# A change to a kernel

A Trainium2 kernel in raw Bass. Each change is traced through the code before it is run; then its result is given, and at the end why.

## The inputs

From the reference program:

~~~python
D_MODEL = 1024
BATCH = 1
SEQ = 256
DEPTH = 2
CHUNK = 64
N_MIXERS = 2
D_FF = 2816
PLE_DIM = 256
S5_GROUP = 16
S5_GROUPS = D_MODEL // S5_GROUP
S5_STATE = 64
SB_HEAD_DIM = 64
SB_HEADS = D_MODEL // SB_HEAD_DIM
Q_BLOCK = 128
N_A = (DEPTH + 1) // 2
N_B = DEPTH // 2
EPS = 1e-6
DT_MIN = 1e-3
DT_MAX = 1e-1
kernel_name = 'hybrid_s5_stickbreaking_macaron'
_drawn_inputs = setup_inputs
def setup_inputs(seed: int = 0) -> dict:
    key = jax.random.key(seed)
    ks = jax.random.split(key, 32)
    f32 = jnp.float32
    nrm = lambda k, shape, s: jax.random.normal(k, shape, f32) * s
    gain = lambda k, shape: 1.0 + 0.02 * jax.random.normal(k, shape, f32)
    d_in = D_MODEL ** -0.5
    a_im0 = math.pi * jnp.arange(S5_STATE, dtype=f32)
    return {
        'x': jax.random.normal(ks[0], (BATCH, SEQ, D_MODEL), f32),
        'p': jax.random.normal(ks[1], (DEPTH, BATCH, SEQ, PLE_DIM), f32),
        'ffn1_norm': gain(ks[2], (DEPTH, D_MODEL)),
        'ffn1_w1': nrm(ks[3], (DEPTH, D_MODEL, D_FF), d_in),
        'ffn1_w3': nrm(ks[4], (DEPTH, D_MODEL, D_FF), d_in),
        'ffn1_w2': nrm(ks[5], (DEPTH, D_FF, D_MODEL), D_FF ** -0.5),
        'mix_norm': gain(ks[6], (DEPTH, D_MODEL)),
        'ffn2_norm': gain(ks[7], (DEPTH, D_MODEL)),
        'ffn2_w1': nrm(ks[8], (DEPTH, D_MODEL, D_FF), d_in),
        'ffn2_w3': nrm(ks[9], (DEPTH, D_MODEL, D_FF), d_in),
        'ffn2_w2': nrm(ks[10], (DEPTH, D_FF, D_MODEL), D_FF ** -0.5),
        'ple_norm': gain(ks[11], (DEPTH, D_MODEL)),
        'ple_proj': nrm(ks[12], (DEPTH, PLE_DIM, D_MODEL), PLE_DIM ** -0.5),
        'ple_gate': nrm(ks[13], (DEPTH, D_MODEL, D_MODEL), d_in),
        's5_w_in': nrm(ks[14], (N_A, D_MODEL, D_MODEL), d_in),
        's5_a_re': -0.5 + 0.01 * jax.random.normal(ks[15], (N_A, S5_GROUPS, S5_STATE), f32),
        's5_a_im': a_im0 + 0.01 * jax.random.normal(ks[16], (N_A, S5_GROUPS, S5_STATE), f32),
        's5_log_dt': jax.random.uniform(ks[17], (N_A, S5_GROUPS), f32,
                                        math.log(DT_MIN), math.log(DT_MAX)),
        's5_b_re': nrm(ks[18], (N_A, S5_GROUPS, S5_STATE, S5_GROUP), (2 * S5_GROUP) ** -0.5),
        's5_b_im': nrm(ks[19], (N_A, S5_GROUPS, S5_STATE, S5_GROUP), (2 * S5_GROUP) ** -0.5),
        's5_c_re': nrm(ks[20], (N_A, S5_GROUPS, S5_GROUP, S5_STATE), S5_STATE ** -0.5),
        's5_c_im': nrm(ks[21], (N_A, S5_GROUPS, S5_GROUP, S5_STATE), S5_STATE ** -0.5),
        's5_d': jax.random.normal(ks[22], (N_A, D_MODEL), f32),
        's5_w_glu': nrm(ks[23], (N_A, D_MODEL, 2 * D_MODEL), d_in),
        'sb_w_qkv': nrm(ks[24], (N_B, D_MODEL, 3 * D_MODEL), d_in),
        'sb_w_o': nrm(ks[25], (N_B, D_MODEL, D_MODEL), d_in),
        'final_norm': gain(ks[26], (D_MODEL,)),
    }
def setup_inputs(seed=0):
    import zlib
    import numpy as np
    out = dict(_drawn_inputs(seed))
    spreads = {}
    factors = {'ffn1_norm': 5.244,
     'mix_norm': 12.838,
     'ffn2_norm': 6.251,
     'ple_norm': 64.0,
     's5_a_re': 64.0,
     's5_b_re': 3.119,
     's5_b_im': 3.188,
     's5_c_re': 3.149,
     's5_c_im': 3.158,
     'final_norm': 7.837}
    for name, (base, spread) in spreads.items():
        noise = np.random.default_rng([zlib.crc32(name.encode()), seed]).standard_normal(out[name].shape)
        drawn = base * np.exp(spread * noise) if base else spread * noise
        out[name] = __import__('jax').numpy.asarray(drawn.astype(out[name].dtype))
    for name, factor in factors.items():
        out[name] = (out[name] * factor).astype(out[name].dtype)
    return out
~~~

## The kernel

This version passes the check below. Parts that the changes do not touch are left out, as marked.

~~~python
from contextlib import ExitStack
import concourse.bass as bass
from concourse import mybir
F32 = mybir.dt.float32
F32R = mybir.dt.float32r
BF16 = mybir.dt.bfloat16
ALU = mybir.AluOpType
ACT = mybir.ActivationFunctionType
P = 128
EPS = 1e-6
HALF = [0, 0, 1, 0, 1, 0, 1, 0, 1, 0]
TURN = 6.28125, 0.0019354820251464844, -1.7484556e-07
# ... lines 13 to 15 left out
        self.kind, self.layer = kind, layer
        self.v = index
        self.n0 = first_chunk
# ... lines 19 to 24 left out
KINDS = [("ffn1", 0), ("s5", 0), ("ffn2", 0), ("ple", 0), ("ffn1", 1), ("attn", 1), ("ffn2", 1), ("ple", 1), ("final", 1)]
# ... lines 26 to 28 left out
    for index, (kind, layer) in enumerate(kinds):
# ... lines 30 to 35 left out
def hybrid_trunk(nc, x, p, ffn1_norm, ffn1_w1, ffn1_w3, ffn1_w2, mix_norm, ffn2_norm, ffn2_w1, ffn2_w3, ffn2_w2,
                 ple_norm, ple_proj, ple_gate, s5_w_in, s5_a_re, s5_a_im, s5_log_dt, s5_b_re, s5_b_im,
                 s5_c_re, s5_c_im, s5_d, s5_w_glu, sb_w_qkv, sb_w_o, final_norm, out, kinds=KINDS):
    _, T, D = x.shape
    DFF = ffn1_w1.shape[2]
    KD = D // P
    TB = T // P
    NG = DFF // 256
    NB = KD // 2
    RING = 3
    stages, n_chunks = plan(kinds)
    NH, DH = 16, 64
    SCALE = DH ** -0.5
    MASKED = -1e30
    H, S = s5_b_re.shape[3], s5_b_re.shape[2]
    NQ = D // (2 * H)
    TAU, NC = 4, T // 4
# ... lines 53 to 58 left out
    with ExitStack() as ctx:
        top = [-(-nc.sbuf_base // 32) * 32]
        spot = {}
        def sb(name, shape, dt=F32, at=None):
            size = 2 if dt == BF16 else 4
            for d in shape[1:]:
                size *= d
            if at is None:
                at = top[0]
                top[0] += -(-size // 32) * 32
            spot[name] = at
            return nc.alloc_sbuf_tensor_at(name, shape, dt, offset=at)
        def sem(name):
            return ctx.enter_context(nc.semaphore(name))
        raw = sb("raw", [P, RING, 1024])
        w_hi = sb("w_hi", [P, RING, 1024], F32R)
        w_lo = sb("w_lo", [P, RING, 1024], F32R)
        xT = sb("xT", [P, KD, T])
        gain = sb("gain", [P, 9 * KD])
        zeros_b = sb("zeros_b", [P, P], BF16)
        mean_sq = sb("mean_sq", [P, TB])
        r_col = sb("r_col", [P, TB])
        minus_half = sb("minus_half", [P, TB])
        half_pi = sb("half_pi", [P, 1])
        op_both = sb("op_both", [P, 2, KD, 2, T], F32R)
        op_hi, op_lo = op_both[:, :, :, 0, :], op_both[:, :, :, 1, :]
        squares = sb("squares", [P, 2, 2, T])
        square_sum = sb("square_sum", [P, 2, T])
        r_diag = sb("r_diag", [P, TB, P])
        r_row = sb("r_row", [P, T])
        gain_rows = sb("gain_rows", [9 * KD, P])
        a_n = sb("a_n", [P, 2, T])
        b_n = sb("b_n", [P, 2, T])
        silu = sb("silu", [P, 2, T])
# ... lines 93 to 95 left out
        rows_in = sb("rows_in", [P, TB, D], at=spot["g_hi"])
# ... lines 97 to 99 left out
        p_hi = sb("p_hi", [P, 2, T], F32R)
        p_lo = sb("p_lo", [P, 2, T], F32R)
# ... lines 102 to 104 left out
        ident = sb("ident", [P, P])
        ones = sb("ones", [P, P])
        half_1 = spot["op_both"] + 2 * KD * T * 4, spot["op_both"] + 3 * KD * T * 4
# ... lines 108 to 110 left out
        z_ops = sb("z_ops", [P, 2, NB, 4, T], F32R, at=spot["w_in_state"])
        turn = sb("turn", [P, 2, NQ, NC])
        turn_cos, turn_sin = turn[:, 0], turn[:, 1]
# ... lines 114 to 120 stand in the diff
        c_rows = sb("c_rows", [P, KD, 2, S], at=half_1[1])
        tmp = sb("tmp", [P, 2, NQ * 32], at=spot["decay"])
        small = sb("small", [P, 32, NQ], at=spot["p_hi"])
        scratch = sb("scratch", [P, 2, 512], at=spot["p_hi"])
# ... lines 125 to 127 left out
        kT = sb("kT", [P, KD, T], at=mixer)
        qT = sb("qT", [P, KD, T], at=mixer + 4 * KD * T)
        val = sb("val", [P, TB, D], at=mixer + 8 * KD * T)
        HW = T + P
# ... lines 132 to 137 stand in the diff
        bank = [ctx.enter_context(nc.psum_tensor(f"bank{b}", [P, 2, T], F32)) for b in range(2)]
        stat = ctx.enter_context(nc.psum_tensor("stat", [P, 512], F32))
        misc = ctx.enter_context(nc.psum_tensor("misc", [P, 512], F32))
        raw_landed = [sem(f"raw_landed{s}") for s in range(RING)]
        hi_done, lo_done, pe_done = sem("hi_done"), sem("lo_done"), sem("pe_done")
# ... lines 143 to 150 left out
        gate_taken, gate_ready, gated = sem("gate_taken"), sem("gate_ready"), sem("gated")
# ... lines 152 to 169 left out
        dve_step = sem("dve_step")
        scanned, state_re, state_im = sem("scanned"), sem("state_re"), sem("state_im")
# ... lines 172 to 178 stand in the diff
        drop_hi_done, drop_lo_done = sem("drop_hi_done"), sem("drop_lo_done")
        exponent_done, att_done, o_done = sem("exponent_done"), sem("att_done"), sem("o_done")
# ... lines 181 to 184 left out
        x_new = sem("x_new")
        op_hi_done, op_lo_done = sem("op_hi_done"), sem("op_lo_done")
        squared = sem("squared")
        squares_used = sem("squares_used")
        sum_ready = sem("sum_ready")
        sum_col = sem("sum_col")
        mean_ready = sem("mean_ready")
        r_ready = sem("r_ready")
        diag_ready = sem("diag_ready")
        r_spread = sem("r_spread")
        r_row_ready = sem("r_row_ready")
        a_taken, b_taken = sem("a_taken"), sem("b_taken")
# ... lines 197 to 206 stand in the diff
        def a_chunk(w, half, col):
            return w[half * 512:(half + 1) * 512, col].rearrange("(k p) c -> p k c", p=P)
        def slot_a(buf, n):
            return buf[:, n % RING, :].rearrange("p (k c) -> p k c", k=4)
        GATE, OUT = 0, 1
# ... lines 212 to 247 left out
        def operand(u, k):
            if u in z_set:
                return [z_ops[:, i, k // 2, k % 2, :] for i in range(2)]
            return op_hi[:, HALF[u], k, :], op_lo[:, HALF[u], k, :]
# ... lines 252 to 258 stand in the diff
        Z_BANKS = len(z_bank)
        o_bank = acc[2][:, 0, :]
        block = ctx.enter_context(nc.Block())
        @block.sync
        def _(sp):
            def load(n, slot, src, shape_k):
                if not isinstance(n, int) or n >= RING:
                    sp.wait_ge(lo_done, n - (RING - 1))
                dst = raw[:, slot, :]
                if shape_k:
                    dst = raw[:, slot, 0:src.shape[1] * src.shape[2]].rearrange("p (k c) -> p k c", k=src.shape[1])
                sp.dma_start(dst, src).then_inc(raw_landed[slot], 16)
            def load_s5_parameters():
                sp.dma_start(s5_rows[:, 0, :], s5_a_re[0].rearrange("(q e) p -> q (e p)", e=2)).then_inc(s5_landed, 16)
                sp.dma_start(s5_rows[:, 1, :], s5_a_im[0].rearrange("(q e) p -> q (e p)", e=2)).then_inc(s5_landed, 16)
# ... lines 274 to 277 left out
            def load_b(i):
                src = (s5_b_re, s5_b_im)[i][0].rearrange("(q e) p h -> (e p) q h", e=2)
# ... lines 280 to 307 left out
            def load_ffn_in_two(st):
# ... lines 309 to 314 left out
                for j in range(NB):
                    for c in range(6):
                        src = w2[512 * c:min(512 * c + 512, DFF), 256 * j:256 * j + 256].rearrange("(k p) c -> p k c", p=P)
                        load(n, n % RING, src, True)
                        n += 1
# ... lines 320 to 328 stand in the diff
                for j in range(NB):
                    load_group(st.n0 + 2 * j, s5_w_in[0], 256 * j)
                for i, (which, j, half) in enumerate(GLU):
                    n, col = st.n0 + 8 + i, (D if which == GATE else 0) + 256 * j
                    load(n, n % RING, a_chunk(s5_w_glu[0], half, slice(col, col + 256)), True)
            def load_attn(st):
                w = sb_w_qkv[0]
                for i in range(8):
                    n, half, kk = st.n0 + i, i // 4, i % 4
                    src = w[256 * kk:256 * kk + 256, 2 * D + 512 * half:2 * D + 512 * half + 512]
                    load(n, n % RING, src.rearrange("(k p) c -> p k c", p=P), True)
# ... lines 340 to 345 stand in the diff
            for tb in range(TB):
                sp.dma_start(rows_in[:, tb, :], x[0, tb * P:(tb + 1) * P, :]).then_inc(rows_landed, 16)
            for st, nxt in zip(stages, stages[1:] + [None]):
                if nxt is not None and nxt.kind == "ple":
                    if any(o.kind == "s5" for o in stages):
                        sp.wait_ge(block_skip, 2)
                    if nxt.q:
                        sp.wait_ge(p_turned, nxt.q)
                    sp.dma_start(p_rows[:, :, :],
                                 p[nxt.layer, 0].rearrange("(b p) c -> p b c", p=P)).then_inc(p_landed, 16)
                if st.kind[:3] == "ffn":
                    (load_ffn_in_two if st.v else load_ffn)(st)
# ... lines 358 to 373 stand in the diff
            pool.memset(ident[:, :], 0.0).then_inc(ident_zeroed, 1)
            pool.memset(ones[:, :], 1.0).then_inc(consts_ready, 1)
            pool.memset(minus_half[:, :], -0.5).then_inc(consts_ready, 1)
# ... lines 377 to 381 left out
            def norm(v):
                pool.wait_ge(mean_ready, v + 1)
                pool.tensor_tensor(r_col[:, :], mean_sq[:, :], minus_half[:, :], ALU.pow).then_inc(r_ready, 1)
# ... lines 385 to 515 left out
            tt(sm(31), ident[:, 0:32], ident[:, 32:64], ALU.add)
            tt(sm(31), sm(31), ident[:, 64:96], ALU.add)
            tt(sm(31), sm(31), ident[:, 96:128], ALU.add)
# ... lines 519 to 524 stand in the diff
                if st.kind == "attn":
                    attention()
        @block.scalar
        def _(act):
# ... lines 529 to 533 left out
            def split_hi(n, slot, uses, width=1024):
                act.wait_ge(raw_landed[slot], uses * 16)
                if not isinstance(n, int) or n >= RING:
                    act.wait_ge(pe_done, n - (RING - 1))
                act.activation(w_hi[:, slot, 0:width], raw[:, slot, 0:width], ACT.Copy).then_inc(hi_done, 1)
            def split(n, width=1024):
                if n < n_chunks:
                    split_hi(n, n % RING, n // RING + 1, width)
            def high_parts(v, u, b):
                act.wait_ge(x_new, 4 * v + b + 1)
                for k in (2 * b, 2 * b + 1):
                    act.activation(op_hi[:, HALF[u], k, :], xT[:, k, :], ACT.Copy,
                                   scale=gain_col(stages[v], k)).then_inc(op_hi_done, 1)
# ... lines 547 to 551 left out
            def prep(v, u, banks=range(NB)):
                for b in banks:
                    if u is not None:
                        high_parts(v, u, b)
                    square(v, b)
# ... lines 557 to 589 left out
                def group(g):
                    n = g * 6 + (n0 - 2)
                    part(n, 2, g)
                    do_g_hi(g - 1, 0)
                    part(n, 3, g)
                    part(n, 4, g)
                    if nxt.kind == "s5" and isinstance(g, int) and g == 1:
                        c_take(1)
                    part(n, 5, g)
                    do_silu(g)
                    part(n, 6, g)
                    if not isinstance(g, int) or g < NG - 1:
                        part(n, 7, g)
# ... lines 603 to 650 left out
            def p_high(q):
                act.wait_ge(p_turned, q + 1)
                act.activation(p_hi[:, :, :], misc[:, :].rearrange("p (k t) -> p k t", k=2), ACT.Copy)\
                    .then_inc(p_hi_done, 1)
            def ple(st, nxt):
# ... lines 656 to 663 stand in the diff
                    act.activation(silu[:, :, :], a_n[:, :, :], ACT.Sigmoid).then_inc(gate_ready, 1)
                    if j < NB - 1:
                        split(st.n0 + 6 + 2 * j)
# ... lines 667 to 685 stand in the diff
                               dt_rows[:, :].unsqueeze(2).broadcast_to([NQ, 2, S]), ACT.Copy).then_inc(rows_spread, 1)
            def s5_take():
                act.wait_ge(s5_turned, 1)
                act.activation(small[:, 2, :], misc[:, P + NQ * 2:P + NQ * 3], ACT.Exp).then_inc(small_ready, 1)
                act.activation(small[:, 0:2, :].rearrange("p i q -> p (i q)"), misc[:, P:P + 2 * NQ], ACT.Copy)\
                    .then_inc(small_ready, 1)
                act.activation(small[:, 3, 0:KD], misc[:, P + NQ * 3:P + NQ * 3 + KD], ACT.Copy).then_inc(small_ready, 1)
            def c_take(b):
                act.wait_ge(c_turned, b + 1)
                for i in range(2):
                    for e in range(2):
                        dst, src = c_half(b, i, e)
# ... lines 698 to 862 left out
            act.activation(gain[:, KD:9 * KD], misc[:, KD:9 * KD], ACT.Copy).then_inc(gain_ready, 1)
# ... lines 864 to 871 left out
            for st, nxt in zip(stages, stages[1:] + [None]):
# ... lines 873 to 875 left out
                    s5(st, nxt)
                if st.kind == "ple":
# ... lines 878 to 890 stand in the diff
                dve.wait_ge(hi_done, n + 1)
                dve.tensor_tensor(w_lo[:, slot, 0:width], raw[:, slot, 0:width], w_hi[:, slot, 0:width].bitcast(F32),
                                  ALU.subtract).then_inc(lo_done, 1)
            def split(n, width=1024):
                if n < n_chunks:
                    split_lo(n, n % RING, width)
            def op_low(v, u, b):
                if u is None:
                    return
                for k in (2 * b, 2 * b + 1):
                    dve.wait_ge(op_hi_done, KD * u + k + 1)
                    dve.scalar_tensor_tensor(out=op_lo[:, HALF[u], k, :], in0=xT[:, k, :],
                                             scalar=gain_col(stages[v], k),
                                             in1=op_hi[:, HALF[u], k, :].bitcast(F32), op0=ALU.mult, op1=ALU.subtract)\
                        .then_inc(op_lo_done, 1)
            def square_sums(v, b):
                dve.wait_ge(squared, 4 * v + b + 1)
                if b == 1:
                    if v:
                        dve.wait_ge(sum_col, v)
                    dve.tensor_tensor(square_sum[:, :, :], squares[:, 0], squares[:, 1], ALU.add).then_inc(squares_used, 2)
                    return
                dve.wait_ge(squares_used, 4 * v + b)
                dve.tensor_tensor(square_sum[:, :, :], square_sum[:, :, :], squares[:, b % 2], ALU.add)\
                    .then_inc(squares_used, 1)
                if b == NB - 1:
                    dve.wait_ge(squares_used, 4 * v + NB)
                    dve.tensor_tensor(square_sum[:, 0], square_sum[:, 0], square_sum[:, 1], ALU.add).then_inc(sum_ready, 1)
            def stat_mean(v):
                dve.wait_ge(sum_col, v + 1)
                dve.tensor_scalar(mean_sq[:, :], stat[:, 0:TB], 1.0 / D, EPS, ALU.mult, ALU.add).then_inc(mean_ready, 1)
# ... lines 922 to 1007 left out
                def group(g):
                    n = g * 6 + (n0 - 2)
                    part(n, 2)
                    do_g_lo(g - 1, 0)
                    part(n, 3)
                    part(n, 4)
                    take_a(n + 1, g)
                    part(n, 5)
                    if isinstance(g, int) and g == NG - 1:
                        take_b(n + 3, g)
                        part(n, 6, blocks=False)
                    else:
                        part(n, 6)
                        take_b(n + 3, g)
                        part(n, 7)
# ... lines 1023 to 1055 left out
                def residual(j):
                    y, xj = pairs[j % 2], xT[:, 2 * j:2 * j + 2, :]
                    dve.wait_ge(pe_done, n0 + 50 + 6 * j)
                    dve.wait_ge(low_copied, copied + 2 * NG + j + 1)
                    dve.tensor_tensor(b_n[:, :, :], y[:, :, 0, :], low_part[:, j % 2], ALU.add).then_inc(down_summed, 1)
                    dve.wait_ge(down_summed, 2 * (summed + j) + 1)
                    dve.scalar_tensor_tensor(out=b_n[:, :, :], in0=b_n[:, :, :], scalar=0.5, in1=r_bc, op0=ALU.mult, op1=ALU.mult)\
                        .then_inc(down_summed, 1)
                    dve.wait_ge(down_summed, 2 * (summed + j) + 2)
                    dve.wait_ge(x_new, 4 * nxt.v)
                    dve.tensor_tensor(xj, xj, b_n[:, :, :], ALU.add).then_inc(x_new, 1)
# ... lines 1067 to 1105 left out
            def ple(st, nxt):
                n0, v = st.n0, nxt.v
                u = nxt.u if nxt.kind != "final" else None
                square_sums(st.v, 3)
# ... lines 1110 to 1120 stand in the diff
                    dve.tensor_tensor(a_n[:, :, :], ple_bank[j][:, :, :], r_bc, ALU.mult).then_inc(gate_taken, 1)
                    if j:
                        op_low(v, u, j - 1)
                    if j == 2:
                        square_sums(v, 1)
                    dve.wait_ge(gate_ready, st.e + j + 1)
                    dve.tensor_tensor(b_n[:, :, :], proj_bank[j][:, :, :], silu[:, :, :], ALU.mult).then_inc(gated, 1)
                    dve.wait_ge(gated, st.e + j + 1)
# ... lines 1129 to 1175 stand in the diff
                    return
                i = s // 2
# ... lines 1178 to 1180 left out
                kk = misc.rearrange("p (i x) -> p i x", i=4)
# ... lines 1182 to 1186 left out
                if 0 in parts:
                    dve.tensor_copy(block_rows(b, c)[0:32], kk[32 * c:32 * c + 32]).then_inc(block_first, 1)
                if 1 in parts:
                    dve.tensor_copy(block_rows(b, c)[32:64, :, 32:P], kk[32 * c:32 * c + 32, :, 0:P - 32]).then_inc(block_first, 1)
# ... lines 1191 to 1385 left out
            for st, nxt in zip(stages, stages[1:] + [None]):
# ... lines 1387 to 1389 left out
                    s5(st, nxt)
                if st.kind == "ple":
# ... lines 1392 to 1405 stand in the diff
                pe.matmul(o, wh, xh, start=start, stop=False, skip_group_check=True)
                pe.matmul(o, wl, xh, start=False, stop=False, skip_group_check=True)
                return pe.matmul(o, wh, xl, start=False, stop=stop, skip_group_check=True)
            def stat_sum(v):
                pe.wait_ge(sum_ready, v + 1)
                for tb in range(TB):
                    mm = pe.matmul(stat[:, tb:tb + 1], square_sum[:, 0, tb * P:(tb + 1) * P], ones[:, 0:1],
                                   start=True, stop=True)
                mm.then_inc(sum_col, 1)
            def part_sum(tile, first=False, last=False):
                for tb in range(TB):
                    mm = pe.matmul(stat[:, tb:tb + 1], tile[:, tb * P:(tb + 1) * P], ones[:, 0:1], start=first and tb == 0,
                                   stop=last, skip_group_check=True)
                if last:
                    mm.then_inc(sum_col, 1)
# ... lines 1421 to 1424 left out
            def chunk_a(n, slot, half, o, u, ready=True, hooks={}, kks=range(4)):
                pe.wait_ge(lo_done, n + 1)
                for kk in kks:
                    k = 4 * half + kk
                    if not ready:
                        pe.wait_ge(op_lo_done, KD * u + k + 1)
                    for m in range(2):
                        wh, wl = (w[:, slot, (kk * 2 + m) * P:(kk * 2 + m + 1) * P] for w in (w_hi, w_lo))
                        mm = products(o[:, m, :], wh, wl, *operand(u, k), k == 0 and m == 0, k == KD - 1)
                    if kk == 3:
                        mm.then_inc(pe_done, 1)
                    if k in hooks:
                        hooks[k]()
            def open_acc():
                for b in range(NB):
                    pe.matmul(acc[b][:, 0, 0:2], zeros_b[:, :], zeros_b[:, 0:2], start=True, stop=True,
                              skip_group_check=True)
            def group(n, o, u, **kw):
                for half in range(2):
                    chunk_a(n + half, (n + half) % RING, half, o, u, **kw)
# ... lines 1445 to 1450 stand in the diff
                            pe.wait_ge(lo_done, n0 + kt + 1)
                        else:
                            pe.wait_ge(x_new, 4 * st.v + 4)
                        for m in range(KD - 2) if early else (KD - 2, KD - 1):
                            wh, wl = (w[:, (n0 + kt) % RING, m * P:(m + 1) * P] for w in (w_hi, w_lo))
                            mm = products(proj_bank[m // 2][:, m % 2, :], wh, wl, p_hi[:, kt, :], p_lo[:, kt, :],
                                          kt == 0 and m % 2 == 0, kt == 1)
                        if not early:
                            mm.then_inc(pe_done, 1)
                group(n0 + 2, ple_bank[0], u, ready=False, hooks={4: lambda: stat_sum(st.v)})
# ... lines 1461 to 1484 stand in the diff
                for i in range(3):
                    pe.transpose(misc[:, P + NQ * i:P + NQ * (i + 1)], s5_rows[:, i, :], ident[0:NQ, 0:NQ])
                pe.transpose(misc[:, P + NQ * 3:P + NQ * 3 + KD], s5_rows[0:KD, 3, :], ident[0:KD, 0:KD]).then_inc(s5_turned, 1)
# ... lines 1488 to 1880 left out
            for st, nxt in zip(stages, stages[1:] + [None]):
# ... lines 1882 to 1884 left out
                    s5(st)
                if st.kind == "ple":
# ... lines 1887 to 1915 stand in the diff
_OUTS = [((1, 256, 1024), 'float32')]
def kernel(**inputs):
# ... lines 1918 to 1927 left out
    for i, (shape, dtype) in enumerate(_OUTS):
# ... lines 1929 to 1934 left out
~~~

## The check

Each version is built for the chip and then run in the instruction-level simulator with its race detector on. The run must end, and the outputs must be finite and agree with the reference within bounds. A version can fail by a data race, a semaphore race, a deadlock, NaN or inf, wrong values, a read of memory that it has not written, or a refusal by the build. The simulator fills memory that was never written with NaN and refuses most reads of bytes that still belong to an earlier tile. The race detector takes semaphore waits and drains, with what follows from them, as order. Queue order serves between TensorE's matmuls and transposes, except in the row-tile case below; on another engine it does not order a compute instruction's write after an earlier compute instruction's read, whatever the distance. It also counts as data races, when nothing orders them, two engines on one PSUM bank and 32-partition quadrant, reads included; two matmuls from different row tiles of one tiling mode into one bank and quadrant; and two Pool instructions in which different Q7 cores both read or both write the same 16 partitions, the cores being counted from each operand's start partition. A wait on an engine's compute instruction covers its earlier compute instructions. Most reads of SBUF or PSUM bytes last written under another tensor's name are refused, padding included.

## Change 1, to the kernel above

~~~diff
--- before.py
+++ after.py
@@ -114,7 +114,6 @@
         decay = sb("decay", [P, NQ, NC])
         dense = sb("dense", [P, 2, 2, NQ * H], at=spot["turn"])
         within = [sb(f"within{i}", [P, NQ // 2, P], at=half_1[1 - i]) for i in range(2)]
-        x_scaled = sb("x_scaled", [P, KD, T], at=half_1[0])
         u_steps = sb("u_steps", [P, NQ, NC], at=spot["g_hi"])
         b_in = sb("b_in", [P, 2, NQ, H], at=half_1[0])
         c_in = sb("c_in", [P, 2, NQ, H], at=half_1[0] + 2 * NQ * H * 4)
@@ -132,6 +131,13 @@
         z_abs, z_exp, z_log, drop, att = (sb(name, [P, DEPTH, HW], at=mixer + 12 * KD * T + 4 * DEPTH * HW * i)
                                            for i, name in enumerate(("z_abs", "z_exp", "z_log", "drop", "att")))
         drop_both = sb("drop_both", [P, DEPTH, 2, HW], F32R, at=mixer + 12 * KD * T + 20 * DEPTH * HW)
+        row_sums = sb("row_sums", [P, TB, 4])
+        gain_all = sb("gain_all", [P, D], at=spot["turn"])
+        x_rows = rows_in
+        x_gained = sb("x_gained", [P, TB, D], at=half_1[0])
+        gate_half = [sb(f"gate_half{tb}", [P, 512], at=spot[n]) for tb, n in enumerate(("silu", "a_n"))]
+        weighed = sb("weighed", [P, 512], at=spot["b_n"])
+        row_squares = sb("row_squares", [P, 512], at=spot["squares"])
         assert top[0] <= nc.sbuf_usable_end
         pairs = [ctx.enter_context(nc.psum_tensor(f"acc{b}", [P, 2, 2, T], F32)) for b in range(NB // 2)]
         acc = [pairs[b // 2][:, b % 2] for b in range(NB)]
@@ -172,7 +178,10 @@
         u_turned, z_turned = sem("u_turned"), sem("z_turned")
         x_back = sem("x_back")
         gelu_done = sem("gelu_done")
-        last_gate = sem("last_gate")
+        last_gate, gate_opened, gate_weighed = sem("last_gate"), sem("gate_opened"), sem("gate_weighed")
+        gain_all_landed = sem("gain_all_landed")
+        x_rows_turned, x_rows_copied, x_rows_new = sem("x_rows_turned"), sem("x_rows_copied"), sem("x_rows_new")
+        rows_squared, rows_gained, sums_step = sem("rows_squared"), sem("rows_gained"), sem("sums_step")
         bank_taken = sem("bank_taken")
         z_done, abs_done, exp_done, log_done = sem("z_done"), sem("abs_done"), sem("exp_done"), sem("log_done")
         drop_done, drop_masked = sem("drop_done"), sem("drop_masked")
@@ -197,10 +206,8 @@
         low_copied, a_normed, down_summed = sem("low_copied"), sem("a_normed"), sem("down_summed")
         silu_done, prod_done = sem("silu_done"), sem("prod_done")
         g_hi_done, g_lo_done = sem("g_hi_done"), sem("g_lo_done")
-        out_turned = sem("out_turned")
-        out_rows = [sem("out_rows0"), sem("out_rows1")]
+        rows_out = [[sem(f"rows_out{tb}{half}") for half in range(2)] for tb in range(2)]
         stored = sem("stored")
-        scaled = sem("scaled")
         def gain_col(st, k):
             i = (8 if st.kind == "final" else 2 * norm_of[st.kind] + st.layer) * KD + k
             return gain[:, i:i + 1]
@@ -252,7 +259,10 @@
         OUT_ORDER = [(j, half) for half in range(2) for j in range(NB)]
         out_bank = [bank[0], bank[1], stat.rearrange("p (k t) -> p k t", k=2), misc.rearrange("p (k t) -> p k t", k=2)]
         ple_bank = [acc[2], acc[0], acc[1], acc[2]]
-        last_bank = [acc[2][:, 0, :], bank[0][:, 0, :]]
+        last_proj = [[bank[0], bank[1]], [misc, acc[0]]]
+        last_gate_bank = [[acc[2], acc[1]], [acc[3], stat]]
+        def flat(t):
+            return t[:, :] if len(t.shape) == 2 else t.rearrange("p a t -> p (a t)")
         proj_bank = [bank[0], bank[1], misc.rearrange("p (k t) -> p k t", k=2), acc[3]]
         val_bank = [[t.rearrange("p a t -> p (a t)") for t in pair] for pair in ((bank[0], bank[1]), (acc[2], acc[3]))]
         z_bank = [misc] + [acc[b].rearrange("p a t -> p (a t)") for b in (0, 1, 3)]
@@ -320,9 +330,15 @@
             def load_group(n, w, col):
                 for half in range(2):
                     load(n + half, (n + half) % RING, a_chunk(w, half, slice(col, col + 256)), True)
-            def load_ple(st):
+            def load_ple(st, nxt):
                 for kt in range(2):
                     load(st.n0 + kt, (st.n0 + kt) % RING, ple_proj[st.layer, kt * P:(kt + 1) * P, :], False)
+                if nxt.kind == "final":
+                    for i in range(8):
+                        half, kk, n = i // 4, i % 4, st.n0 + 2 + i
+                        src = ple_gate[st.layer, 256 * kk:256 * kk + 256, 512 * half:512 * half + 512]
+                        load(n, n % RING, src.rearrange("(k p) c -> p k c", p=P), True)
+                    return
                 for j in range(NB):
                     load_group(st.n0 + 2 + 2 * j, ple_gate[st.layer], 256 * j)
             def load_s5(st):
@@ -340,6 +356,8 @@
                 for j in range(NB):
                     load_group(st.n0 + 8 + 4 * j, w, D + 256 * j)
                     load_group(st.n0 + 10 + 4 * j, w, 256 * j)
+                sp.wait_ge(state_im, NB)
+                sp.dma_start(gain_all[:, :], final_norm.unsqueeze(0).broadcast_to([P, D])).then_inc(gain_all_landed, 16)
                 for i, (j, half) in enumerate(OUT_ORDER):
                     n = st.n0 + 24 + i
                     load(n, n % RING, a_chunk(sb_w_o[0], half, slice(256 * j, 256 * j + 256)), True)
@@ -358,16 +376,15 @@
                 if st.kind == "s5":
                     load_s5(st)
                 if st.kind == "ple":
-                    load_ple(st)
+                    load_ple(st, nxt)
                 if st.kind == "attn":
                     load_attn(st)
                 if st.kind == "final":
                     for tb in range(TB):
                         for half in range(2):
-                            cols = slice(half * D // 2, (half + 1) * D // 2)
-                            for i in range(2):
-                                sp.wait_ge(out_rows[i], 2 * tb + half + 1)
-                            sp.dma_start(out[0, tb * P:(tb + 1) * P, cols], rows_in[:, tb, cols]).then_inc(stored, 16)
+                            cols = slice(half * 512, half * 512 + 512)
+                            sp.wait_ge(rows_out[tb][half], 1 + tb * half)
+                            sp.dma_start(out[0, tb * P:(tb + 1) * P, cols], x_rows[:, tb, cols]).then_inc(stored, 16)
                     sp.wait_ge(stored, 16 * 2 * TB)
         @block.gpsimd
         def _(pool):
@@ -519,6 +536,12 @@
             for i in range(2):
                 pool.memset(w_state_out[:, 0, 16 * i:16 * i + 16], 0.0).then_inc(state_zeroed, 1)
             for st in stages:
+                if st.kind == "final":
+                    for tb in range(TB):
+                        pool.wait_ge(mean_ready, st.v + 1 + tb)
+                        pool.tensor_tensor(r_col[:, tb:tb + 1], mean_sq[:, tb:tb + 1], minus_half[:, tb:tb + 1], ALU.pow)\
+                            .then_inc(r_ready, 1)
+                    continue
                 norm(st.v)
                 if st.v == 0 and any(o.kind == "s5" for o in stages):
                     s5_parameters()
@@ -656,8 +679,10 @@
                 split(st.n0 + 3)
                 split(st.n0 + 4)
                 split(st.n0 + 5)
-                groups = NB - 1 if nxt.kind == "final" else NB
-                for j in range(groups):
+                if nxt.kind == "final":
+                    ple_rows(st, nxt)
+                    return
+                for j in range(NB):
                     act.wait_ge(gate_taken, 4 * st.q + j + 1)
                     if st.e or j:
                         act.wait_ge(gated, st.e + j)
@@ -667,19 +692,54 @@
                         split(st.n0 + 7 + 2 * j)
                     else:
                         split(st.n0 + 12)
-                    prep(nxt.v, nxt.u if nxt.kind != "final" else None, [j])
-                if nxt.kind == "final":
-                    last_tiles(st, nxt)
-            def last_tiles(st, nxt):
-                j = NB - 1
-                for m in range(2):
-                    act.wait_ge(gate_taken, 4 * st.q + j + m + 1)
-                    act.wait_ge(gated, st.e + j)
-                    act.activation(silu[:, m, :], a_n[:, m, :], ACT.Sigmoid).then_inc(gate_ready, 1)
-                act.wait_ge(squares_used, 4 * nxt.v + 2)
-                for m in range(2):
-                    act.wait_ge(x_new, 4 * nxt.v + j + m + 1)
-                    act.activation(squares[:, j % 2, m], xT[:, 2 * j + m, :], ACT.Square).then_inc(squared, 1)
+                    prep(nxt.v, nxt.u, [j])
+            def ple_rows(st, nxt):
+                def copy_rows(tb, half):
+                    act.wait_ge(x_rows_turned, 2 * half + tb + 1)
+                    act.activation(x_rows[:, tb, 512 * half:512 * half + 512], flat((acc[1], stat)[tb]), ACT.Copy)\
+                        .then_inc(x_rows_copied, 1)
+                def open_gate(i, tb, half, part=slice(0, 512)):
+                    if half:
+                        act.wait_ge(last_gate, i - 1)
+                    else:
+                        act.wait_ge(pe_done, n + 6)
+                    act.wait_ge(r_ready, st.v + 1)
+                    if half and part.start == 0:
+                        act.wait_ge(gate_weighed, tb + 1)
+                    act.activation(gate_half[tb][:, part], flat(last_gate_bank[tb][half])[:, part], ACT.Sigmoid,
+                                   scale=r_col[:, tb:tb + 1]).then_inc(gate_opened, 1)
+                def square_rows(i, tb, cols, part):
+                    act.wait_ge(x_rows_new, i + 1)
+                    if i:
+                        act.wait_ge(rows_squared, i)
+                    act.activation(row_squares[:, 0:cols.stop - cols.start], x_rows[:, tb, cols], ACT.Square,
+                                   accum_out=row_sums[:, tb, part:part + 1]).then_inc(rows_squared, 1)
+                n = st.n0
+                copy_rows(0, 0)
+                split(n + 6)
+                copy_rows(1, 0)
+                copy_rows(0, 1)
+                split(n + 7)
+                copy_rows(1, 1)
+                split(n + 8)
+                open_gate(0, 0, 0)
+                open_gate(1, 1, 0)
+                split(n + 9)
+                act.wait_ge(squares_used, 4 * st.v + 4)
+                square_rows(0, 0, slice(0, 512), 0)
+                square_rows(1, 1, slice(0, 512), 0)
+                open_gate(2, 0, 1)
+                open_gate(3, 1, 1, slice(0, 256))
+                square_rows(2, 0, slice(512, 1024), 1)
+                open_gate(4, 1, 1, slice(256, 512))
+                square_rows(3, 1, slice(512, 768), 1)
+                square_rows(4, 1, slice(768, 1024), 2)
+                act.wait_ge(rows_gained, 3)
+                for tb in range(TB):
+                    act.wait_ge(r_ready, nxt.v + 1 + tb)
+                    half = 1 - tb
+                    act.activation(x_rows[:, tb, 512 * half:512 * half + 512], x_gained[:, tb, 512 * half:512 * half + 512], ACT.Copy,
+                                   scale=r_col[:, tb:tb + 1]).then_inc(rows_out[tb][half], 1)
             def s5_in():
                 act.wait_ge(s5_landed, 16 * 4)
                 act.activation(s5_rows[:, 2, :].rearrange("q (e p) -> q e p", e=2),
@@ -878,13 +938,6 @@
                     ple(st, nxt)
                 if st.kind == "attn":
                     attention(st, nxt)
-                if st.kind == "final":
-                    act.wait_ge(r_ready, st.v + 1)
-                    for tb in range(TB):
-                        for j in range(1, NB, 2):
-                            act.wait_ge(out_turned, j + 1)
-                            act.activation(rows_in[:, tb, 256 * j:256 * j + 256], acc[j][:, tb, :], ACT.Copy,
-                                           scale=r_col[:, tb:tb + 1]).then_inc(out_rows[1], 1)
         @block.vector
         def _(dve):
             def split_lo(n, slot, width=1024):
@@ -1110,11 +1163,15 @@
                 split(n0 + 3)
                 split(n0 + 4)
                 stat_mean(st.v)
+                if nxt.kind == "final":
+                    split(n0 + 5)
+                    ple_rows(st, nxt)
+                    return
                 stat_diag(st.v)
                 split(n0 + 5)
                 stat_row(st.v)
                 dve.wait_ge(r_row_ready, st.v + 1)
-                for j in range(NB - 1 if nxt.kind == "final" else NB):
+                for j in range(NB):
                     dve.wait_ge(pe_done, n0 + 4 + 2 * j)
                     if st.e or j:
                         dve.wait_ge(gate_ready, st.e + j)
@@ -1129,47 +1186,72 @@
                     dve.wait_ge(x_new, 4 * v)
                     xj = xT[:, 2 * j:2 * j + 2, :]
                     dve.tensor_tensor(xj, xj, b_n[:, :, :], ALU.add).then_inc(x_new, 1)
-                    if nxt.kind == "final" and j < NB - 2:
-                        dve.wait_ge(x_new, 4 * v + j + 1)
-                        scale(nxt, 2 * j)
-                        scale(nxt, 2 * j + 1)
                     if j < NB - 1:
                         split(n0 + 6 + 2 * j)
                         split(n0 + 7 + 2 * j)
-                if nxt.kind == "final":
-                    last_tiles(st, nxt)
                 split(n0 + 12)
                 op_low(v, u, NB - 1)
-                if nxt.kind != "final":
-                    square_sums(v, 2)
-            def scale(nxt, k):
-                dve.tensor_scalar(x_scaled[:, k, :], xT[:, k, :], gain_col(nxt, k), None, ALU.mult).then_inc(scaled, 1)
-            def last_tiles(st, nxt):
-                j, v = NB - 1, nxt.v
-                def gate(m):
-                    dve.wait_ge(last_gate, m + 1)
-                    dve.wait_ge(gate_ready, st.e + j)
-                    dve.tensor_tensor(a_n[:, m, :], last_bank[m], r_row[:, :], ALU.mult).then_inc(gate_taken, 1)
-                def weigh(m):
-                    dve.wait_ge(gate_ready, st.e + j + m + 1)
-                    dve.tensor_tensor(b_n[:, m, :], proj_bank[j][:, m, :], silu[:, m, :], ALU.mult).then_inc(gated, 1)
-                def residual(m):
-                    dve.wait_ge(gated, st.e + j + m + 1)
-                    dve.wait_ge(x_new, 4 * v)
-                    xk = xT[:, 2 * j + m, :]
-                    dve.tensor_tensor(xk, xk, b_n[:, m, :], ALU.add).then_inc(x_new, 1)
-                gate(0)
-                dve.wait_ge(x_new, 4 * v + j)
-                scale(nxt, 2 * j - 2)
-                weigh(0)
-                gate(1)
-                residual(0)
-                weigh(1)
-                residual(1)
-                scale(nxt, 2 * j - 1)
-                for m in range(2):
-                    dve.wait_ge(x_new, 4 * v + j + m + 1)
-                    scale(nxt, 2 * j + m)
+                square_sums(v, 2)
+            def ple_rows(st, nxt):
+                n, v = st.n0, nxt.v
+                def weigh(i, tb, half, part=slice(0, 512)):
+                    cols = slice(512 * half + part.start, 512 * half + part.stop)
+                    dve.wait_ge(gate_opened, i + 1)
+                    if i:
+                        dve.wait_ge(x_rows_new, i)
+                    w = weighed[:, part]
+                    dve.tensor_tensor(w, flat(last_proj[tb][half])[:, part], gate_half[tb][:, part], ALU.mult).then_inc(gate_weighed, 1)
+                    dve.wait_ge(gate_weighed, i + 1)
+                    dve.wait_ge(x_rows_copied, 4)
+                    dve.tensor_tensor(x_rows[:, tb, cols], x_rows[:, tb, cols], w, ALU.add).then_inc(x_rows_new, 1)
+                def gain_rows_of(i, tb, cols):
+                    dve.wait_ge(gain_all_landed, 16)
+                    dve.wait_ge(x_rows_new, i + 1)
+                    dve.tensor_tensor(x_gained[:, tb, cols], x_rows[:, tb, cols], gain_all[:, cols], ALU.mult).then_inc(rows_gained, 1)
+                sums = [0]
+                def part_mean(squared_parts, tb, part, last):
+                    dve.wait_ge(rows_squared, squared_parts)
+                    o = mean_sq[:, tb:tb + 1] if last else row_sums[:, tb, 3:4]
+                    if part == 0:
+                        op = dve.tensor_scalar(o, row_sums[:, tb, 0:1], 1.0 / D, EPS, ALU.mult, ALU.add)
+                    else:
+                        dve.wait_ge(sums_step, sums[0])
+                        op = dve.scalar_tensor_tensor(out=o, in0=row_sums[:, tb, part:part + 1], scalar=1.0 / D,
+                                                      in1=row_sums[:, tb, 3:4], op0=ALU.mult, op1=ALU.add)
+                    if last:
+                        op.then_inc(mean_ready, 1)
+                    else:
+                        sums[0] += 1
+                        op.then_inc(sums_step, 1)
+                def scale_rows(tb, half):
+                    cols = slice(512 * half, 512 * half + 512)
+                    dve.tensor_scalar(x_rows[:, tb, cols], x_gained[:, tb, cols], r_col[:, tb:tb + 1], None, ALU.mult)\
+                        .then_inc(rows_out[tb][half], 1)
+                split(n + 6)
+                split(n + 7)
+                split(n + 8)
+                weigh(0, 0, 0)
+                weigh(1, 1, 0)
+                split(n + 9)
+                gain_rows_of(0, 0, slice(0, 512))
+                gain_rows_of(1, 1, slice(0, 512))
+                weigh(2, 0, 1)
+                weigh(3, 1, 1, slice(0, 256))
+                gain_rows_of(2, 0, slice(512, 1024))
+                part_mean(1, 0, 0, False)
+                part_mean(3, 0, 1, True)
+                weigh(4, 1, 1, slice(256, 512))
+                part_mean(3, 1, 0, False)
+                part_mean(4, 1, 1, False)
+                gain_rows_of(3, 1, slice(512, 768))
+                part_mean(5, 1, 2, True)
+                dve.wait_ge(r_ready, v + 1)
+                dve.wait_ge(rows_gained, 4)
+                scale_rows(0, 0)
+                dve.wait_ge(r_ready, v + 2)
+                dve.tensor_scalar(x_rows[:, 1, 512:768], x_gained[:, 1, 512:768], r_col[:, 1:2], None, ALU.mult).then_inc(rows_out[1][1], 1)
+                dve.scalar_tensor_tensor(out=x_rows[:, 1, 768:1024], in0=x_rows[:, 1, 768:1024], scalar=r_col[:, 1:2],
+                                         in1=gain_all[:, 768:1024], op0=ALU.mult, op1=ALU.mult).then_inc(rows_out[1][1], 1)
             def s5_blocks(c, parts=(0, 1)):
                 s = block_at(c)
                 if s is None:
@@ -1392,14 +1474,6 @@
                     ple(st, nxt)
                 if st.kind == "attn":
                     attention(st, nxt)
-                if st.kind == "final":
-                    stat_mean(st.v)
-                    dve.wait_ge(r_ready, st.v + 1)
-                    for tb in range(TB):
-                        for j in range(0, NB, 2):
-                            dve.wait_ge(out_turned, j + 1)
-                            dve.tensor_scalar(rows_in[:, tb, 256 * j:256 * j + 256], acc[j][:, tb, :], r_col[:, tb:tb + 1],
-                                              None, ALU.mult).then_inc(out_rows[0], 1)
         @block.tensor
         def _(pe):
             def products(o, wh, wl, xh, xl, start, stop):
@@ -1445,6 +1519,9 @@
             def ple(st, nxt):
                 n0, u = st.n0, st.u
                 pe.wait_ge(p_lo_done, st.q + 1)
+                if nxt.kind == "final":
+                    ple_rows(st)
+                    return
                 for early in (True, False):
                     for kt in range(2):
                         if early:
@@ -1461,24 +1538,66 @@
                 group(n0 + 4, ple_bank[1], u, hooks={0: lambda: stat_spread(st.v)})
                 group(n0 + 6, ple_bank[2], u)
                 pe.wait_ge(gate_taken, 4 * st.q + 1)
-                if nxt.kind != "final":
-                    group(n0 + 8, ple_bank[3], u)
-                    return
-                pe.wait_ge(gated, st.e + 1)
-                def tile(half, m, kk):
-                    n, k = n0 + 8 + half, 4 * half + kk
-                    wh, wl = (w[:, n % RING, (kk * 2 + m) * P:(kk * 2 + m + 1) * P] for w in (w_hi, w_lo))
-                    return products(last_bank[m], wh, wl, *operand(u, k), k == 0, k == KD - 1)
+                group(n0 + 8, ple_bank[3], u)
+            def ple_rows(st):
+                n0, u, v = st.n0, st.u, st.v
+                def moving(o, xh, xl, wh, wl, start, stop):
+                    pe.matmul(o, xh, wh, start=start, stop=False, skip_group_check=True)
+                    pe.matmul(o, xh, wl, start=False, stop=False, skip_group_check=True)
+                    return pe.matmul(o, xl, wh, start=False, stop=stop, skip_group_check=True)
+                pe.wait_ge(down_summed, 2 * (NB * (st.f - 2) + 2) + 1)
+                for kt in range(2):
+                    pe.wait_ge(lo_done, n0 + kt + 1)
+                    for tb in range(TB):
+                        toks = slice(tb * P, tb * P + P)
+                        for half in range(2):
+                            cols = slice(512 * half, 512 * half + 512)
+                            wh, wl = (w[:, (n0 + kt) % RING, cols] for w in (w_hi, w_lo))
+                            mm = moving(flat(last_proj[tb][half]), p_hi[:, kt, toks], p_lo[:, kt, toks], wh, wl, kt == 0, kt == 1)
+                    mm.then_inc(pe_done, 1)
+                def gate(tb, i, kk, part=slice(0, 512)):
+                    n, half, k = n0 + 2 + i, i // 4, 2 * (i % 4) + kk
+                    xh, xl = (o[:, HALF[u], k, tb * P:tb * P + P] for o in (op_hi, op_lo))
+                    wh, wl = (w[:, n % RING, 512 * kk + part.start:512 * kk + part.stop] for w in (w_hi, w_lo))
+                    return moving(flat(last_gate_bank[tb][half])[:, part], xh, xl, wh, wl, k == 0, k == KD - 1)
+                def turn_rows(tb, half):
+                    if half:
+                        pe.wait_ge(x_new, 4 * v + 4)
+                        pe.wait_ge(x_rows_copied, tb + 1)
+                    elif tb:
+                        pe.wait_ge(mean_ready, v + 1)
+                    for k in range(4):
+                        mm = pe.transpose(flat((acc[1], stat)[tb])[:, P * k:P * k + P], xT[:, 4 * half + k, tb * P:tb * P + P], ident[:, :])
+                    mm.then_inc(x_rows_turned, 1)
+                pe.wait_ge(down_summed, 2 * (NB * (st.f - 2) + 3) + 1)
+                for i in range(6):
+                    pe.wait_ge(lo_done, n0 + 3 + i)
+                    if i == 4:
+                        pe.wait_ge(x_rows_copied, 4)
+                    for kk in range(2):
+                        if i < 4:
+                            pe.wait_ge(op_lo_done, KD * u + 2 * i + kk + 1)
+                        for tb in range(TB):
+                            mm = gate(tb, i, kk)
+                        if kk:
+                            mm.then_inc(pe_done, 1)
+                        if (i, kk) == (0, 1):
+                            turn_rows(0, 0)
+                        if (i, kk) == (1, 0):
+                            stat_sum(v)
+                        if (i, kk) == (2, 0):
+                            turn_rows(1, 0)
+                            turn_rows(0, 1)
+                        if (i, kk) == (3, 0):
+                            turn_rows(1, 1)
                 pe.wait_ge(lo_done, n0 + 9)
-                for kk in range(4):
-                    for m in range(2):
-                        mm = tile(0, m, kk)
-                mm.then_inc(pe_done, 1)
-                pe.wait_ge(lo_done, n0 + 10)
-                for m in range(2):
-                    for kk in range(4):
-                        mm = tile(1, m, kk)
-                    mm.then_inc(last_gate, 1)
+                for tb, parts in ((0, (slice(0, 512),)), (1, (slice(0, 256), slice(256, 512)))):
+                    for part in parts:
+                        for i in (6, 7):
+                            pe.wait_ge(lo_done, n0 + 3 + i)
+                            for kk in range(2):
+                                mm = gate(tb, i, kk, part)
+                        mm.then_inc(last_gate, 1)
             def s5_turn():
                 pe.wait_ge(s5_landed, 16 * 4)
                 pe.wait_ge(rows_spread, 1)
@@ -1887,29 +2006,6 @@
                     ple(st, nxt)
                 if st.kind == "attn":
                     attention(st)
-                if st.kind == "final":
-                    def rows(j):
-                        pe.wait_ge(scaled, 2 * j + 2)
-                        pe.wait_ge(gate_taken, 4 * st.q - 2 + (0, 1, 3, 3)[j])
-                        for tb in range(TB):
-                            for k in range(2):
-                                mm = pe.transpose(acc[j][:, tb, k * P:(k + 1) * P], x_scaled[:, 2 * j + k, tb * P:(tb + 1) * P],
-                                                  ident[:, :])
-                        mm.then_inc(out_turned, 1)
-                    pe.wait_ge(squares_used, 4 * st.v + 2)
-                    part_sum(square_sum[:, 0], first=True)
-                    part_sum(square_sum[:, 1])
-                    pe.wait_ge(squared, 4 * st.v + 3)
-                    part_sum(squares[:, 0, 0])
-                    part_sum(squares[:, 0, 1])
-                    rows(0)
-                    rows(1)
-                    pe.wait_ge(squared, 4 * st.v + 4)
-                    part_sum(squares[:, 1, 0])
-                    pe.wait_ge(squared, 4 * st.v + 5)
-                    part_sum(squares[:, 1, 1], last=True)
-                    rows(2)
-                    rows(3)
 _INS = ['x', 'p', 'ffn1_norm', 'ffn1_w1', 'ffn1_w3', 'ffn1_w2', 'mix_norm', 'ffn2_norm', 'ffn2_w1', 'ffn2_w3',
         'ffn2_w2', 'ple_norm', 'ple_proj', 'ple_gate', 's5_w_in', 's5_a_re', 's5_a_im', 's5_log_dt', 's5_b_re',
         's5_b_im', 's5_c_re', 's5_c_im', 's5_d', 's5_w_glu', 'sb_w_qkv', 'sb_w_o', 'final_norm']
~~~

### Trace

1. Diff, in order.
- SBUF: `x_scaled` goes. `row_sums` is new; `gain_all` at `turn`, `x_gained` at `half_1[0]`, `gate_half` at `silu`/`a_n`, `weighed` at `b_n`, `row_squares` at `squares`; `x_rows` is `rows_in`.
- Semaphores: gate, row, sum and `rows_out` ones added; `out_turned`, `out_rows`, `scaled` removed.
- PSUM: `last_proj` = bank0, bank1 / misc, acc0; `last_gate_bank` = acc2, acc1 / acc3, stat.
- SP: the last ple loads eight 256x512 gate chunks; `gain_all` is loaded in attention; stores wait on `rows_out`.
- Pool: the final norm works per token block.
- ACT, DVE, PE: new `ple_rows`; the old last tiles and final stage go.

2. Chunk layout. `src = ple_gate[..., 256*kk:256*kk+256, 512*half:512*half+512]` becomes [P,2,512], 1024 words, one slot. PE reads `512 * kk + part.start` with k = 2*(i%4)+kk. i=0 gives k=0,1; i=3 gives k=6,7; i=7 gives k=6,7 of half 1. Start at k=0 and stop at k=7 are right. Outputs are at most 512 fp32, one bank.

3. Can the ring stall? PE projection gives `pe_done` n0+1 and n0+2, and gate i=0..5 gives n0+3..n0+8. ACT `split(n+6)` needs n0+4 (i=1), `split(n+7)` n0+5 (i=2), `split(n+8)` n0+6 (i=3), `split(n+9)` n0+7 (i=4). At i=2 PE waits for `mean_ready`; DVE issues `stat_mean` after chunk n0+4 and before chunk n0+5, so it arrives. At i=4 PE waits for `x_rows_copied` 4, and ACT's four copies precede `split(n+8)`. No cycle appears.

4. Transposes: PE order is (0,0), (1,0), (0,1), (1,1), giving `x_rows_turned` 1,2,3,4. ACT waits for 2*half+tb+1 = 1,2,3,4 in the same order. Reuse of acc1 waits for copied 1 and of stat for copied 2. Could (0,0) read xT blocks 2 and 3 too soon? The preceding wait on `down_summed` for the last residual covers DVE's earlier residuals. Half 1 waits for `x_new` 4*v+4. The stat sum is read before (1,0) overwrites stat, because of `mean_ready`. The formula's `st.f` is set in omitted lines; the printed lines show nothing against it.

5. Aliases. `gate_half` is written after `pe_done` n+6, which follows DVE through `lo_done` and ACT's older reads through `hi_done`. `weighed` follows `gate_opened`, itself behind PE's wait on `x_new`. `row_squares` waits for `squares_used` 4*st.v+4, the count after bank 3 is summed. `x_gained` takes the 8192 bytes that `x_scaled` had, also written then during this gate. `gain_all` at `turn` depends on omitted users of the mixer region; nothing printed decides it.

6. Sums: `rows_squared` 1..5 are (0,p0), (1,p0), (0,p1), (1,p1), (1,p2). DVE waits for 1 and 3 for block 0, then 3, 4, 5 for block 1. `sums_step` waits are 1, 2, 3, matching three increments. `mean_ready` rises twice, and Pool answers each. `r_col` column 0 is rewritten only after `rows_squared` 3, behind open_gate(2); column 1 after 5, behind open_gate(4).

7. Stores: `rows_out[0][0]` gets one from `scale_rows`, `[0][1]` and `[1][0]` one each from ACT, `[1][1]` two from DVE. SP waits for `1 + tb * half`: 1, 1, 1, 2. Overwriting `x_rows` follows the squares through `r_ready` and the products through `rows_gained`.

8. Now the split gate at the end. PE runs
`for tb, parts in ((0, (slice(0, 512),)), (1, (slice(0, 256), slice(256, 512))))` and then `mm.then_inc(last_gate, 1)` per part. Block 0 finishes acc1 and gives `last_gate` 1. Block 1 columns 0:256 give 2, columns 256:512 give 3. Both parts of block 1 write `flat(last_gate_bank[1][1])`, which is `stat`. `stat` is [P,512] fp32, 2048 bytes per partition: a single bank.

9. Is ACT's first read of that bank ordered against PE's second part? `open_gate(3, 1, 1, slice(0, 256))` waits `last_gate` for i-1 = 2, then `r_ready` st.v+1 and `gate_weighed` 2. It reads stat[:, 0:256] on 128 partitions. After the increment to 2, PE goes straight to i=6, kk=0 of columns 256:512. Its only waits are `lo_done` n0+9 and n0+10, both already met by the first part. Those four gate calls are twelve matmuls writing stat[:, 256:512] on all four quadrants.

10. Could anything else order them? PE waits for nothing from ACT after `x_rows_copied` 4, and ACT does not wait for `last_gate` 3 until open_gate(4). Columns are disjoint, but the Trainium skill's PSUM page says a TensorE write and a ScalarE read on the same bank and quadrant collide even at disjoint columns, and that guarding must go by bank. The removed code kept its two halves in acc2 and bank0, separate banks; this one does not.

11. Other same-bank sharing: acc1 is complete before open_gate(2); acc2 and acc3 are complete at `pe_done` n+6; bank0, bank1, misc and acc0 have their projections finished before DVE reads them. Those close.

12. Weighing: counts, layout and aliases close where lines are printed. The unordered pair is PE's writes to stat[:, 256:512] against ACT's Sigmoid read of stat[:, 0:256], with no semaphore path either way on any schedule. The forecast is a PSUM bank conflict reported as a data race in the last ple.

Verdict before the run: it fails with a data race (chance of passing: 4 in 100).

### Result

The version failed with a data race.

~~~text
PsumBankConflict: PSUM bank conflict (core 0): Activation READ(stat) and the earlier PE WRITE(stat) both use PSUM bank 6, partitions 0-31, and nothing orders them: the earlier instruction is PE instruction #7073 and engine Activation is only synchronized with PE instructions through #7061.
Prior Instruction I-12333 :  PE Matmult out=[dt.float32@stat_set+256:[[512, 128], [1, 256]]] in=[dt.float32r@w_hi_50_set+768:[[3072, 128], [1, 256]], dt.float32r@op_both_59_set+3968:[[8192, 128], [1, 128]]] start_tensor_calc=False stop_tensor_calc=True tile_size=(128, 128) tile_position=(0, 0)  update:S[last_gate]++1
Current Instruction I-3164 : ACT Activation wait:S[gate_weighed]>=2 out=[dt.float32@gate_half1_113_set:[[512, 128], [1, 256]]] in=[dt.float32@stat_set:[[512, 128], [1, 256]], 0, dt.float32@r_col_56_set+1:[[2, 128], [1, 1]], 0] func=ActivationFunctionType.Sigmoid  update:S[gate_opened]++1
~~~

## Trying a fix

Steps 9 and 10 found it: PE #7073 writes `stat` columns 256:512 in bank 6, while ACT's `open_gate(3, ...)` reads 0:256, synchronized only through #7061. Block 1's two parts need separate banks throughout; `acc[2]` suits the second after `gate_opened` 1, keeping the overlap.

~~~diff
--- before.py
+++ after.py
@@ -264,4 +264,6 @@
         def flat(t):
             return t[:, :] if len(t.shape) == 2 else t.rearrange("p a t -> p (a t)")
+        def gate_part(tb, half, part):
+            return flat(acc[2] if part.start else last_gate_bank[tb][half])[:, part]
         proj_bank = [bank[0], bank[1], misc.rearrange("p (k t) -> p k t", k=2), acc[3]]
         val_bank = [[t.rearrange("p a t -> p (a t)") for t in pair] for pair in ((bank[0], bank[1]), (acc[2], acc[3]))]
@@ -707,5 +709,5 @@
                     if half and part.start == 0:
                         act.wait_ge(gate_weighed, tb + 1)
-                    act.activation(gate_half[tb][:, part], flat(last_gate_bank[tb][half])[:, part], ACT.Sigmoid,
+                    act.activation(gate_half[tb][:, part], gate_part(tb, half, part), ACT.Sigmoid,
                                    scale=r_col[:, tb:tb + 1]).then_inc(gate_opened, 1)
                 def square_rows(i, tb, cols, part):
@@ -1560,5 +1562,5 @@
                     xh, xl = (o[:, HALF[u], k, tb * P:tb * P + P] for o in (op_hi, op_lo))
                     wh, wl = (w[:, n % RING, 512 * kk + part.start:512 * kk + part.stop] for w in (w_hi, w_lo))
-                    return moving(flat(last_gate_bank[tb][half])[:, part], xh, xl, wh, wl, k == 0, k == KD - 1)
+                    return moving(gate_part(tb, half, part), xh, xl, wh, wl, k == 0, k == KD - 1)
                 def turn_rows(tb, half):
                     if half:
@@ -1575,9 +1577,11 @@
                     if i == 4:
                         pe.wait_ge(x_rows_copied, 4)
+                        pe.wait_ge(gate_opened, 1)
                     for kk in range(2):
                         if i < 4:
                             pe.wait_ge(op_lo_done, KD * u + 2 * i + kk + 1)
                         for tb in range(TB):
-                            mm = gate(tb, i, kk)
+                            for part in (slice(0, 256), slice(256, 512)) if tb and i > 3 else (slice(0, 512),):
+                                mm = gate(tb, i, kk, part)
                         if kk:
                             mm.then_inc(pe_done, 1)
~~~

All eight products of block 1's last quarter go to `acc[2]`, so after `last_gate` 2 PE leaves `stat` alone. `gate_opened` 1 orders the reuse behind ACT's read of `acc[2]`. That read needs only `pe_done` n+6, given at i=3, so no cycle forms. Each bank has its own start at k=0. The remaining risk is a later fault in the new final rows, such as `gain_all` over `turn`, whose neighbours are partly left out. Chance of passing: 84 in 100.

The patched version passed the check.

The run shows that the check finds no race in the patched version and that the outputs stay within bounds; the patched version was not run on a chip. The patch cures the fault. It gives up some freedom: from i=4 on, block 0's products and block 1's first part also wait for `gate_opened` 1, which only block 1's second part in `acc[2]` needs. The forecast's "needs only `pe_done` n+6" is false: `act.wait_ge(r_ready, st.v + 1)` and ACT's earlier splits and copies also precede that read. None of them waits for PE's work at i=4 or later, so there is still no cycle. The two parts also did not strictly "need separate banks": with both in `stat`, `open_gate(3, ...)` could wait for `last_gate` 3, at the price of the overlap.

## Why change 1 failed

The rule goes by PSUM bank and 32-partition quadrant, not by column. The Trainium skill's PSUM page reports that a TensorE write and a ScalarE read of one bank and quadrant raise `PSUM_COLLISION` even at disjoint columns, with mostly wrong reads. On a chip the fault appears when the two accesses overlap in time, which nothing here prevents. Before the change, the two last tiles lay in acc2 and bank0, so PE could fill one while the other was read.

The trace in hindsight. The forecast of the trace was right, by the right cause. Steps 8 to 10 decided it, and they hold.

Step 4 (`st.f`) and step 5 (`gain_all` at `turn`) rested on left-out lines. The patched version keeps those lines and passed, so the simulator found nothing there. No second fault showed.

To carry over. When a matmul output is split by columns so that another engine can start on the first part, check that the parts lie in different PSUM banks. If they share a bank and quadrant, every TensorE write there must be ordered before or after the read, not only the writes to the columns read.
